# A change to a kernel

A Trainium2 kernel in Tile for eight cores. Each change is traced through the code before it is run; then its result is given, and at the end why.

## The inputs

From the reference program:

~~~python
D_MODEL = 1024
BATCH = 1
SEQ = 512
DEPTH = 2
CHUNK = 64
QBLOCK = 128
HEAD_DIM = 64
HEADS_A = 8
HEADS_B = 8
WIDTH_A = HEADS_A * HEAD_DIM
WIDTH_B = HEADS_B * HEAD_DIM
D_MIX = WIDTH_A + WIDTH_B
IDX_HEADS = 8
IDX_DIM = 64
TOPK_MAX = 256
N_BUCKETS = 32
MAX_DISTANCE = 128
ALPHA = (2.0 * DEPTH) ** 0.25
DN_BETA = (8.0 * DEPTH) ** -0.25
LN_EPS = 1e-5
SPLIT_SIZES = (WIDTH_A, WIDTH_A, WIDTH_A, WIDTH_A,
               WIDTH_B, WIDTH_B, WIDTH_B, WIDTH_B,
               IDX_HEADS * IDX_DIM, IDX_DIM, IDX_HEADS)
N_IN = int(sum(SPLIT_SIZES))
SPLIT_POINTS = tuple(int(v) for v in np.cumsum(SPLIT_SIZES)[:-1])
V_COLS = ((2 * WIDTH_A, 3 * WIDTH_A), (4 * WIDTH_A + 2 * WIDTH_B, 4 * WIDTH_A + 3 * WIDTH_B))
kernel_name = "hybrid_stickbreak_dsa_deepnorm"
_drawn_inputs = setup_float32
def setup_float32(seed: int = 0) -> dict:
    key = jax.random.key(0)
    k_x, k_in, k_out, k_g, k_b, k_rb = jax.random.split(key, 6)
    x = jax.random.normal(k_x, (BATCH, SEQ, D_MODEL), jnp.float32)
    col_scale = np.ones((N_IN,), np.float32)
    for lo, hi in V_COLS:
        col_scale[lo:hi] = DN_BETA
    w_in = (jax.random.normal(k_in, (DEPTH, D_MODEL, N_IN), jnp.float32)
            * (D_MODEL ** -0.5) * jnp.asarray(col_scale))
    w_out = jax.random.normal(k_out, (DEPTH, D_MIX, D_MODEL), jnp.float32) * (D_MIX ** -0.5) * DN_BETA
    ln_g = 1.0 + 0.02 * jax.random.normal(k_g, (DEPTH, D_MODEL), jnp.float32)
    ln_b = 0.02 * jax.random.normal(k_b, (DEPTH, D_MODEL), jnp.float32)
    rel_bias = 0.5 * jax.random.normal(k_rb, (N_BUCKETS, HEADS_B), jnp.float32)
    return {"x": x, "w_in": w_in, "w_out": w_out, "ln_g": ln_g, "ln_b": ln_b,
            "rel_bias": rel_bias}
def setup_float32(seed=0):
    import zlib
    import numpy as np
    out = dict(_drawn_inputs(seed))
    spreads = {}
    factors = {'rel_bias': 6.778}
    for name, (base, spread) in spreads.items():
        noise = np.random.default_rng([zlib.crc32(name.encode()), seed]).standard_normal(out[name].shape)
        drawn = base * np.exp(spread * noise) if base else spread * noise
        out[name] = __import__('jax').numpy.asarray(drawn.astype(out[name].dtype))
    for name, factor in factors.items():
        out[name] = (out[name] * factor).astype(out[name].dtype)
    return out
def setup_inputs():
    return {k: jnp.asarray(v).astype(jnp.bfloat16) for k, v in setup_float32(0).items()}
~~~

## The kernel

This version passes the check below. Parts that the changes do not touch are left out, as marked.

~~~python
import math
import numpy as np
import ml_dtypes
import concourse.bass as bass
from concourse import mybir
BF = mybir.dt.bfloat16
F32 = mybir.dt.float32
ALU = mybir.AluOpType
AF = mybir.ActivationFunctionType
AX = mybir.AxisListType
ALPHA = (2.0 * 2) ** 0.25
NEG = -1.0e30
NCORE = 8
TOPK = 128
# ... lines 15 to 42 stand in the diff
def _bucket_ranges():
    return [8, 12, 16, 23, 32, 46, 64, 91]
def _bucket(rel):
    n = abs(rel)
    if n < 8:
        b = n
    else:
        b = 7 + sum(n >= e for e in _bucket_ranges())
    return b + (16 if rel > 0 else 0)
def _constants():
    p = np.arange(128)
    ident = np.eye(128)
    i2 = (p[:, None] % 64 == np.arange(64)[None, :]).astype(np.float32)
    tril = -(p[:, None] >= p[None, :]).astype(np.float32)
    nones = -np.ones((128, 128))
    smask = NEG * (p[:, None] >= p[None, :])
    cst = np.concatenate([ident, i2, -i2, tril, nones, smask], axis=1).astype(ml_dtypes.bfloat16)
    onehot = np.zeros((32, 1024), np.float32)
    for i in range(1023):
        onehot[_bucket(i - 511), i] = 1.0
    tie = (0x8D00 + np.arange(512)).astype(np.uint16).view(ml_dtypes.bfloat16)
    pen = np.empty((NCORE, 512), ml_dtypes.bfloat16)
    for c in range(NCORE):
# ... lines 66 to 84 stand in the diff
    x, w_in, w_out = ins["x"], ins["w_in"], ins["w_out"]
    ln_g, ln_b, rel_bias = ins["ln_g"], ins["ln_b"], ins["rel_bias"]
    out = outs[0]
    cst_np, onehot_np, pen_np = _constants()
    cst_d = nc.inline_tensor(cst_np, name="cst_const")
# ... lines 90 to 96 stand in the diff
    groups = [list(range(NCORE))]
    with tc.sbuf_pool(name="cp", bufs=1) as cp, tc.sbuf_pool(name="wp", bufs=1) as wp, \
            tc.sbuf_pool(name="sp", bufs=1) as sp, \
            tc.psum_pool(name="pp", bufs=1) as pp:
        def bank(i, shape, dtype, name):
            return pp.tile(shape, dtype, name=name, tag=f"bank{i}")
        nc.scalar.preload_act_table_set("natural_log_exp_and_others")
        xr = cp.tile([128, 512], BF, name="xr")
        for hf in range(2):
            (nc.sync if hf == 0 else nc.scalar).dma_start(
                out=xr[64 * hf:64 * hf + 64, :], in_=x[0, bass.ds(pid * 64, 64), 512 * hf:512 * hf + 512])
        idt = cp.tile([128, 256], BF, name="idt")
        nc.gpsimd.dma_start(out=idt[:], in_=cst_d[:, 0:256])
        ident, i2 = idt[:, 0:128], idt[:, 128:192]
        wix, wh, wo = [], [], []
        for l in range(2):
            wix.append(wp.tile([128, 8, 584], BF, name=f"wix{l}"))
            wh.append(wp.tile([128, 8, 4, 2, 64], BF, name=f"wh{l}"))
# ... lines 115 to 121 left out
        def load_idx(l):
            if l == 0:
                yield nc.sync.dma_start(out=wix[l][:, :, 512:584], in_=wv[l][:, :, 4608:4680])
                for h in range(2):
                    yield nc.sync.dma_start(out=wix[l][:, 4 * h:4 * h + 4, 0:512], in_=wv[l][:, 4 * h:4 * h + 4, 4096:4608])
            else:
                for h in range(4):
                    yield nc.sync.dma_start(out=wix[l][:, 2 * h:2 * h + 2, :], in_=wv[l][:, 2 * h:2 * h + 2, 4096:4680])
        def load_heads(l, which):
            for i in which:
                for ab in range(2):
                    yield nc.sync.dma_start(out=wh[l][:, :, i, ab, :],
                                            in_=wv[l][:, :, bass.ds(pid * 64 + (ab * 2048 + i * 512), 64)])
        def load_out(l):
            for k in (4, 5, 6, 7, 0, 1, 2, 3):
                yield nc.sync.dma_start(out=wo[l][:, k, :], in_=ov[l][:, k, :])
        list(load_idx(0))
        rb = cp.tile([32, 8], BF, name="rb")
        oh = cp.tile([32, 576], BF, name="oh")
        cst = cp.tile([128, cst_np.shape[1] - 256], BF, name="cst")
# ... lines 142 to 150 stand in the diff
            for t, src in ((grow[l], ln_g), (brow[l], ln_b)):
                for hf in range(2):
                    yield nc.sync.dma_start(out=t[64 * hf:64 * hf + 64, :],
                                            in_=src[l, 512 * hf:512 * hf + 512].partition_broadcast(64))
        def load_const(which):
            if which == 0:
# ... lines 157 to 163 stand in the diff
        def load_bias():
            src = bass.AP(tensor=scr[:, :].tensor, offset=0, ap=[[1, 64], [576, 8], [1, 512]])
            nc.sync.dma_start(out=kTa[0:64], in_=src)
        def later_loads(first, depth, *groups):
            paced = []
            for g in groups:
                for ld in g:
                    after(ld, paced[-depth] if len(paced) >= depth else first)
                    paced.append(ld)
        def after_bias(copies):
            nc.scalar.dma_start(out=scr[:, :], in_=copies[1][0])
            load_bias()
        after_step = {
            (0, "dsb"): after_bias,
            (0, "qg"): lambda ins: later_loads(ins, 4, load_norm(0), load_out(0)),
            (0, "oa"): lambda ins: later_loads(ins, 4, load_idx(1), load_heads(1, (1, 0))),
            (1, "qg"): lambda ins: later_loads(ins, 3, load_out(1), load_norm(1)),
        }
        qz = cp.tile([128, 512], BF, name="qz")
        nc.gpsimd.memset(qz[64:128], 0.0)
        warm = cp.tile([128, 512], BF, name="warm")
        nc.vector.memset(warm[:], 1.0)
        ones1 = cp.tile([1, 64], BF, name="ones1")
        nc.gpsimd.memset(ones1[:], 1.0)
        epst = cp.tile([128, 1], F32, name="epst")
        nc.gpsimd.memset(epst[:], 1e-5 / ALPHA ** 2)
        qbd = []
        for l in range(2):
            t = cp.tile([128, 4, 128], BF, name=f"qbd{l}")
            nc.gpsimd.memset(t[:], 0.0)
            qbd.append(t)
        lna = cp.tile([128, 1], F32, name="lna")
        nc.gpsimd.memset(lna[:], -math.log(ALPHA))
        def spare(l):
            return [b for b in range(1, 8) if l < 0 or b not in BANKS[l]["yr"]]
        def keep_warm(n, b):
            if n:
                t = bank(b, [128, 512], F32, "idle")
# ... lines 202 to 208 stand in the diff
        gBa = [cp.tile([128, 8, 64], BF, name=f"gBa{l}") for l in range(2)]
        mAa = [cp.tile([64, 8, 64], BF, name=f"mAa{l}") for l in range(2)]
# ... lines 211 to 225 stand in the diff
                def exchange(dst, src, full, sm):
                    inc = cc.remote_dma_broadcast_einops(dst, src, remote_sem=sm, rearrange="R P S F -> S P R F")
# ... lines 228 to 236 stand in the diff
                    for k in range(2):
                        nc.tensor.transpose(tp[:, k, :], hn[:, 256 * q + 128 * k:256 * q + 128 * k + 128], ident)
# ... lines 239 to 256 stand in the diff
                else:
                    later_loads(kio_copy, 4, load_heads(1, (3, 2)))
                psw = bank(free[3], [128, 8], F32, "psw")
                rows = [hTo[:, (k % 4) // 2, 2 * (k // 4) + k % 2, :] for k in range(8)]
                for k in range(8):
                    for hh in range(2):
                        nc.tensor.matmul(psw[64 * hh:64 * hh + 64, :], lhsT=rows[k], rhs=wix[l][:, k, 576:584],
                                         start=(k == 0), stop=(k == 7))
                psq = bank(free[0], [128, 4, 64], F32, "psq")
                for h in range(2):
                    for j in range(4):
                        for k in range(4 * h, 4 * h + 4):
                            nc.tensor.matmul(psq[:, j, :], lhsT=wix[l][:, k, 128 * j:128 * j + 128], rhs=rows[k],
                                             start=(j == 0 and k == 0), stop=(j == 3 and k == 7))
                    keep_warm(FILL[l][1][h], free[4])
                for hh in range(2):
                    s = slice(64 * hh, 64 * hh + 64)
                    nc.scalar.copy(qbd[l][s, :, s], psq[s, :, :])
                w4 = sp.tile([128, 4], BF, name="w4")
                for hh in range(2):
                    s = slice(64 * hh, 64 * hh + 64)
                    nc.vector.tensor_copy(w4[s, :], psw[s, hh::2])
                dg = sp.tile([128, 4, 64], BF, name="dg")
                nc.vector.tensor_tensor(out=dg[:], in0=i2.unsqueeze(1).to_broadcast([128, 4, 64]),
                                        in1=w4[:].unsqueeze(2).to_broadcast([128, 4, 64]), op=ALU.mult)
                sa = bank(0, [128, 256], F32, "sa")
                sb = sp.tile([128, 512], F32, name="sb")
                def score(j, weights, terms):
                    for hf in range(2):
                        nc.tensor.matmul(sa[64 * hf:64 * hf + 64, :], lhsT=weights, rhs=terms[:, hf::2],
                                         start=(j < 0), stop=(j == 3))
                score(-1, ones1[:], pen)
                steps = {}
                def step(f):
                    steps[f.__name__] = f
                    return f
                def steps_of(name, keys):
                    def add(f):
                        for k in keys:
                            steps[f"{name}{k}"] = lambda k=k: f(k)
                        return f
                    return add
# ... lines 299 to 301 left out
                @steps_of("zp", range(4))
                def _(j):
                    zp[j] = opened(f"zp{j}", [128, 512])
                    nc.tensor.matmul(zp[j][:], lhsT=qbd[l][:, j, :], rhs=kia[l][:].rearrange("p r f -> p (r f)"),
                                     start=True, stop=True)
                @steps_of("rl", range(4))
# ... lines 308 to 312 left out
                steps_of("sc", range(4))(lambda j: score(j, dg[:, j, :], rl[j]))
                steps_of("fx", range(6))(lambda i: keep_warm(2, BANKS[l][f"fx{i}"]))
                steps["fw"] = lambda: keep_warm(FILL[0][4], BANKS[0]["fw"])
                @step
                def bps():
                    P["bps"] = [bank(b, [8, 288], F32, "bps") for b in BANKS[l]["bps"]]
                    for hf in range(2):
                        nc.tensor.matmul(P["bps"][hf][:], lhsT=rb[:], rhs=oh[:, 288 * hf:288 * hf + 288], start=True,
                                         stop=True)
                @step
                def dsb():
                    t = cp.tile([8, 576], BF, name="dsb")
                    last = [nc.scalar.copy(t[:, 288 * hf:288 * hf + 288], P["bps"][hf][:]) for hf in range(2)][1]
                    return last, (t[:],)
                l1 = sp.tile([128, 4, 8], F32, name="l1")
                l2 = sp.tile([128, 4, 8], F32, name="l2")
                wk = sp.tile([128, 4, 64], F32, name="wk")
                qs = sp.tile([128, 2], F32, name="qs")
                guess = sp.tile([128, 1], F32, name="guess")
                ge = sp.tile([128, 512], BF, name="ge")
                cnt = sp.tile([128, 1], F32, name="cnt")
                jc = sp.tile([128, 512], BF, name="jc")
                cand = sp.tile([128, 512], F32, name="cand")
                idx = sp.tile([128, 1], F32, name="idx")
                pick = sp.tile([128, 24], F32, name="pick")
                hit = sp.tile([128, 1], F32, name="hit")
                near = sp.tile([128, 24], F32, name="near")
                hj = sp.tile([1, 64], F32, name="hj")
                miss = sp.tile([1, 1], F32, name="miss")
                val = sp.tile([128, 1], F32, name="val")
                pj = sp.tile([128, 24], F32, name="pj")
                vsw = sp.tile([128, 1], F32, name="vsw")
                thr = sp.tile([128, 1], F32, name="thr")
                mpen = sp.tile([128, 512], BF, name="mpen")
                sbp = sp.tile([128, 512], F32, name="sbp")
                P = {}
                @step
                def S1():
                    for i in range(4):
                        nc.vector.max(out=l1[:, i, :], in_=sa[:, i::4])
                @step
                def S2():
                    for i in range(4):
                        nc.vector.match_replace(out=wk[:, i, :], in_to_replace=l1[:, i, :], in_values=sa[:, i::4],
                                                imm_value=3 * NEG)
                @step
                def sbc():
                    for sg_ in range(2):
                        for hf in range(2):
                            nc.scalar.mul(sb[64 * sg_:64 * sg_ + 64, 256 * hf:256 * hf + 256],
                                          sa[64 * hf:64 * hf + 64, :], 1.0 - 2.0 * sg_)
                @step
# ... lines 365 to 371 stand in the diff
                        nc.vector.max(out=l2[:, i, :], in_=wk[:, i, :])
                @step
                def QS():
                    nc.vector.tensor_reduce(out=qs[:], in_=l2[:, :, 3::4].rearrange("p s c -> p c s"), axis=AX.X,
                                            op=ALU.add)
                @step
                def tg():
                    P["tg"] = opened("tg", [128, 1])
                    nc.tensor.matmul(P["tg"][:], lhsT=w12, rhs=qs[:, 0:1], start=True, stop=False)
                    nc.tensor.matmul(P["tg"][:], lhsT=w16, rhs=qs[:, 1:2], start=False, stop=True)
                @steps_of("gues", "s")
                def _(k):
                    nc.vector.tensor_scalar(out=guess[:], in0=P["tg"][:], scalar1=selc[:, 1:2], scalar2=selc[:, 2:3],
                                            op0=ALU.max, op1=ALU.min)
                @steps_of("g", "e")
                def _(k):
                    nc.vector.tensor_scalar(out=ge[:], in0=sb[:], scalar1=guess[:, 0:1], scalar2=None, op0=ALU.is_ge)
                @steps_of("cn", "t")
                def _(k):
                    nc.scalar.activation(jc[:], ge[:], AF.Copy, accum_out=cnt[:])
                @steps_of("can", "d")
                def _(k):
                    nc.vector.scalar_tensor_tensor(out=cand[:], in0=ge[:], scalar=-FAR, in1=sb[:], op0=ALU.mult,
                                                   op1=ALU.add)
                @steps_of("id", "x")
                def _(k):
                    nc.vector.tensor_scalar(out=idx[:], in0=cnt[:], scalar1=-1.0, scalar2=selc[:, 0:1], op0=ALU.mult,
                                            op1=ALU.add)
                @steps_of("pic", "k")
                def _(k):
                    nc.vector.tensor_scalar(out=pick[:], in0=ranks, scalar1=idx[:, 0:1], scalar2=0.0, op0=ALU.is_equal,
                                            op1=ALU.add, accum_out=hit[:])
                @steps_of("p", (1, 2, 3, 4, 5))
                def _(k):
                    i = 8 * ((k - 1) // 2)
                    if k % 2:
                        nc.vector.max(out=near[:, i:i + 8], in_=cand[:])
                    else:
                        nc.vector.match_replace(out=cand[:], in_to_replace=near[:, i:i + 8], in_values=cand[:],
                                                imm_value=-3.0e38)
                @step
                def hp():
                    P["hp"] = opened("hp", [1, 64])
                    nc.tensor.matmul(P["hp"][:], lhsT=hit[:], rhs=iif[:, 0:64], start=True, stop=True)
                @steps_of("h", "j")
                def _(k):
                    nc.vector.tensor_scalar(out=hj[:], in0=P["hp"][:], scalar1=1.0 / 1024, scalar2=0.0,
                                            op0=ALU.not_equal, op1=ALU.add, accum_out=miss[:])
                @steps_of("va", "l")
                def _(k):
                    nc.vector.scalar_tensor_tensor(out=pj[:], in0=pick[:], scalar=1.0, in1=near[:], op0=ALU.mult,
                                                   op1=ALU.mult, accum_out=val[:])
                @steps_of("vs", "w")
                def _(k):
                    nc.vector.tensor_copy(vsw[0:64, :], val[64:128, :])
                    nc.vector.tensor_copy(vsw[64:128, :], val[0:64, :])
                @steps_of("th", "r")
                def _(k):
                    nc.vector.scalar_tensor_tensor(out=thr[:], in0=val[:], scalar=vsw[:, 0:1], in1=selc[:, 3:4],
                                                   op0=ALU.subtract, op1=ALU.mult)
                @steps_of("I", "f")
                def _(k):
                    missed = nc.vector.value_load(miss[:].bitcast(mybir.dt.int32))
                    with tc.If(missed > 0):
                        lst = sp.tile([128, 128], F32, name="lst")
                        wa = sp.tile([128, 256], F32, name="wa")
                        for i in range(16):
                            m8 = lst[:, 8 * i:8 * i + 8]
                            cur = sa if i == 0 else wa
                            nc.vector.max(out=m8, in_=cur[:])
                            if i < 15:
                                nc.vector.match_replace(out=wa[:], in_to_replace=m8, in_values=cur[:],
                                                        imm_value=3 * NEG)
                        lsw = sp.tile([128, 128], F32, name="lsw")
                        nc.vector.tensor_copy(lsw[0:64, :], lst[64:128, :])
                        nc.vector.tensor_copy(lsw[64:128, :], lst[0:64, :])
                        nc.vector.tensor_tensor(out=lst[:], in0=lst[:], in1=lsw[:, ::-1], op=ALU.max)
                        nc.vector.tensor_reduce(out=thr[:], in_=lst[:], axis=AX.X, op=ALU.min)
                        nc.vector.tensor_scalar(out=thr[:], in0=thr[:], scalar1=0.5 * NEG, scalar2=None, op0=ALU.max)
                @steps_of("mpe", "n")
                def _(k):
                    nc.vector.tensor_scalar(out=mpen[:], in0=sbp[:], scalar1=thr[:, 0:1], scalar2=NEG,
                                            op0=ALU.is_lt, op1=ALU.mult)
# ... lines 455 to 466 stand in the diff
                eg = sp.tile([128, 512], F32, name="eg")
                sg = sp.tile([128, 8, 64], BF, name="sg")
                gB = sp.tile([128, 4, 64], BF, name="gB")
# ... lines 470 to 482 stand in the diff
                        P["v"] = opened("v0", [128, 4, 128])
# ... lines 484 to 495 stand in the diff
                def eg2():
                    nc.scalar.activation(eg[:], eg[:], AF.Ln, bias=1.0)
# ... lines 498 to 506 stand in the diff
                        nc.gpsimd.tensor_copy(gB[64 * hh:64 * hh + 64, :, :], gBa[l][64:128, hh::2, :])
                spl, at, lns = {}, {}, {}
                for b in range(4):
                    lns[b] = sp.tile([128, 512], F32, name=f"ab{b}")
                    spl[b] = sp.tile([128, 512], BF, name=f"spl{b}")
                    at[b] = sp.tile([128, 512], BF, name=f"at{b}")
                def stick(key, b, stop):
                    n = 512 - 128 * b
                    P[key] = opened(key, [128, 512])
                    nc.tensor.matmul(P[key][:, 0:n], lhsT=kT[:, 128 * b:128 * b + 128], rhs=qz[:, 128 * b:],
                                     start=True, stop=False)
                    nc.tensor.matmul(P[key][:, 0:128], lhsT=ident, rhs=spen, start=False, stop=stop)
                    return n
                steps_of("za", range(4))(lambda b: stick(f"za{b}", b, True))
                steps_of("e", range(4))(lambda b: nc.scalar.activation(
                    lns[b][:, 0:512 - 128 * b], P[f"za{b}"][:, 0:512 - 128 * b], AF.Exp))
                steps_of("c", range(4))(lambda b: nc.gpsimd.tensor_scalar(
                    out=lns[b][:, 0:512 - 128 * b], in0=lns[b][:, 0:512 - 128 * b], scalar1=CAP, scalar2=None,
                    op0=ALU.min))
                steps_of("l", range(4))(lambda b: nc.scalar.activation(
                    lns[b][:, 0:512 - 128 * b], lns[b][:, 0:512 - 128 * b], AF.Ln, bias=1.0))
                steps_of("sp", range(4))(lambda b: nc.vector.tensor_tensor(
                    out=spl[b][:, 0:512 - 128 * b], in0=P[f"za{b}"][:, 0:512 - 128 * b],
                    in1=lns[b][:, 0:512 - 128 * b], op=ALU.max))
                @steps_of("zb", range(4))
                def _(b):
                    n = stick(f"zb{b}", b, False)
                    for b2 in range(b, 4):
                        nc.tensor.matmul(P[f"zb{b}"][:, 128 * (b2 - b):n], lhsT=tril if b2 == b else nones,
                                         rhs=spl[b2][:, 0:512 - 128 * b2], start=False, stop=(b2 == 3))
                steps_of("at", range(4))(lambda b: nc.scalar.activation(
                    at[b][:, 0:512 - 128 * b], P[f"zb{b}"][:, 0:512 - 128 * b], AF.Exp))
                @step
                def oa():
                    P["oa"] = opened("oa", [64, 512])
                    for b in range(4):
# ... lines 543 to 555 stand in the diff
                @steps_of("lg", range(4))
                def _(j):
                    P[f"lg{j}"] = opened(f"lg{j}", [128, 512])
                    for hh in range(2):
                        nc.tensor.matmul(P[f"lg{j}"][64 * hh:64 * hh + 64, :], lhsT=qBa[:, 2 * j + hh, :],
                                         rhs=kTa[:, 2 * j + hh, :], start=True, stop=True)
                steps_of("nx", range(4))(lambda j: nc.vector.tensor_tensor_reduce(
                    out=lm[j][:], in0=P[f"lg{j}"][:], in1=mpen[:], scale=-1.0, scalar=3.0e38, op0=ALU.add, op1=ALU.min,
                    accum_out=nmx[j][:]))
# ... lines 565 to 579 stand in the diff
                    for b in range(4):
                        for hh in range(2):
                            s = slice(64 * hh, 64 * hh + 64)
                            nc.tensor.matmul(P[f"op{j}"][s, :], lhsT=vBa[l][:, 2 * j + hh, 64 * b:64 * b + 64],
                                             rhs=pT[j][:, b, s], start=(b == 0), stop=(b == 3))
                steps_of("mB", range(4))(lambda j: nc.vector.tensor_tensor(
                    out=mB[j][:], in0=P[f"op{j}"][:], in1=gB[:, j, :], op=ALU.mult))
                y, added = [], []
                @step
                def yr():
                    for q in range(2):
                        y.append(bank(BANKS[l]["yr"][q], [128, 256], F32, f"y{q}"))
                        nc.tensor.matmul(y[q][:], lhsT=ident, rhs=hn[:, 256 * q:256 * q + 256], start=True, stop=False)
                def out_proj(k, m):
                    added.append(k)
                    for q in range(2):
                        for hf in range(2):
                            o = 512 * hf + 256 * q
                            nc.tensor.matmul(y[q][64 * hf:64 * hf + 64, :], lhsT=m, rhs=wo[l][:, k, o:o + 256],
                                             start=False, stop=(len(added) == 8))
                steps_of("yB", range(4))(lambda j: out_proj(4 + j, mB[j][:]))
                steps_of("y", "A")(lambda _: [out_proj(k, mA4[:, k, :]) for k in range(4)])
                for name in ORDER[l]:
                    done = steps[name]()
# ... lines 604 to 608 left out
                for q in range(2):
                    nc.scalar.activation(jk[:, 256 * q:256 * q + 256], y[q][:], AF.Square, accum_out=st[:, 2 + q:3 + q])
                    nc.vector.tensor_reduce(out=st[:, 1 - q:2 - q], in_=y[1 - q][:], axis=AX.X, op=ALU.add)
                pst = bank(spare(l)[0], [128, 4], F32, "pst")
                nc.tensor.matmul(pst[:], lhsT=iif, rhs=st[:], start=True, stop=True)
                keep_warm(FILL[l][3], spare(l)[4])
                mv = sp.tile([128, 2], F32, name="mv")
                nc.vector.tensor_reduce(out=mv[:], in_=pst[:].rearrange("p (a b) -> p a b", b=2), axis=AX.X, op=ALU.add)
                nv = sp.tile([128, 1], F32, name="nv")
                nc.vector.scalar_tensor_tensor(out=nv[:], in0=mv[:, 0:1], scalar=mv[:, 0:1], in1=mv[:, 1:2],
                                               op0=ALU.mult, op1=ALU.subtract)
                lv = sp.tile([128, 1], F32, name="lv")
                nc.scalar.activation(lv[:], nv[:], AF.Ln, scale=-1.0, bias=epst[:, 0:1])
                rstd = sp.tile([128, 1], F32, name="rstd")
                nc.scalar.activation(rstd[:], lv[:], AF.Exp, scale=-0.5)
                yo = sp.tile([128, 512], BF, name="yo", bufs=2)
                t = sp.tile([128, 512], F32, name="t")
                for q in range(2):
                    c = slice(256 * q, 256 * q + 256)
                    nc.vector.scalar_tensor_tensor(out=t[:, c], in0=y[q][:], scalar=mv[:, 0:1], in1=grow[l][:, c],
                                                   op0=ALU.subtract, op1=ALU.mult)
                for q in range(2):
                    c = slice(256 * q, 256 * q + 256)
# ... lines 632 to 640 stand in the diff
                    o = 512 * hf + 256 * q
                    (nc.sync if hf == 0 else nc.scalar).dma_start(
                        out=out[0, :, o:o + 256].rearrange("(s r) c -> r s c", r=64), in_=fin[q][64 * hf:64 * hf + 64])
~~~

## The check

Each version is built for the chip and then run in the instruction-level simulator with its race detector on. The run must end, and the outputs must be finite and agree with the reference within bounds. A version can fail by a data race, a semaphore race, a deadlock, NaN or inf, wrong values, a read of memory that it has not written, or a refusal by the build. The simulator fills memory that was never written with NaN and refuses most reads of bytes that still belong to an earlier tile. Tile gives a tile its slot at its first write; tiles of one tag take their slots in the order in which the code first writes them, while other ready work may be reordered; a deadlock over slots is found when the kernel is built.

## Change 1, to the kernel above

~~~diff
--- before.py
+++ after.py
@@ -15,28 +15,34 @@
 CAP = 2.0 ** 60
 FAR = 2.0 ** 101
 ORDER = [t.split() for t in (
-    "yr zp0 zp1 rl0 zp2 rl1 zp3 rl2 sc0 rl3 sc1 sc2 sc3 fw S1 S2 pk0 S3 sbc QS bps tg dsb pk1 guess sbq ge cand "
-    "pq0 cnt p1 kT pq1 idx pick p2 XkT hp qg p3 pg0 qz XqB hj p4 za3 za1 p5 e3 za2 e1 pg1 c3 val c1 vsw l3 thr e2 "
-    "za0 If eg1 sp3 v0 c2 e0 mpen lg2 l1 v1 c0 gc nx2 v2 l2 sp1 ex2 lg0 sp2 v3 cg l0 rs2 zb2 ps2 v sp0 zb3 pt2 "
-    "at2 zb1 at3 XvB pT2 eg2 nx0 zb0 at1 sg lg1 at0 lg3 nx1 ex0 XgB oa nx3 ex1 fx0 mA ex3 fx1 rs1 rs0 XmA ps0 op2 "
-    "rs3 ps1 gcp pt0 ps3 pt1 pT0 pt3 mB2 pT1 op0 pT3 yB2 mB0 op1 op3 mB1 acp yB0 mB3 yB1 yB3 yA",
-    "pq0 zp2 zp0 rl2 zp1 zp3 rl0 rl1 pq1 rl3 sc0 qg sc1 sc2 sc3 pk0 qz S1 XqB S2 pk1 S3 sbc QS tg kT v0 guess sbq "
-    "XkT ge za3 za1 cand za0 e3 za2 e1 pg0 c3 p1 e2 cnt c1 p2 pg1 l3 e0 sp3 p3 c2 l1 idx lg3 p4 c0 lg2 l2 v1 eg1 "
-    "p5 v2 gc sp2 v3 cg pick l0 sp1 hp v val zb2 sp0 zb1 at2 vsw XvB hj eg2 thr zb0 If mpen at1 zb3 sg nx3 yr at0 "
-    "lg1 nx2 at3 lg0 ex3 oa XgB nx1 ex2 fx0 mA ex1 fx1 nx0 XmA fx2 rs2 rs1 rs3 ex0 ps2 fx3 gcp ps3 ps1 pt2 rs0 "
-    "pt3 ps0 pT2 pt1 pT3 pt0 pT1 acp op2 pT0 op3 mB2 op1 op0 yB2 mB0 yA mB1 mB3 yB3 yB0 yB1",
+    "yr zp1 zp0 rl1 zp2 rl0 zp3 rl2 rl3 sc0 sc1 sc2 sc3 fw S1 S2 pk0 S3 sbc bps QS tg dsb sbq pk1 guess ge pq0 "
+    "cand cnt pq1 pq2 p1 pq3 idx pick pk2 p2 qg pk3 qz XqB hp kT pg0 hj p3 XkT za3 za2 e3 za0 p4 e2 c3 za1 e0 pg1 "
+    "p5 c2 e1 pg2 l3 c1 pg3 sp3 l2 val vsw zb3 sp2 eg1 thr c0 zb2 If at3 gc lg3 mpen at2 lg0 l1 lg1 nx3 v0 cg l0 "
+    "sp1 v1 ex3 nx1 v2 sp0 v3 eg2 rs3 zb0 ps3 nx0 v sg pt3 ex1 zb1 XvB pT3 XgB at0 rs1 lg2 ps1 at1 nx2 ex0 oa ex2 "
+    "rs0 fx0 ps0 gcp oae fx1 rs2 ps2 pt0 XmA pt1 pT0 pt2 pT1 op3 op0 mB3 op1 pT2 yB3 mB1 mB0 op2 yB1 mB2 yB0 acp "
+    "yB2 yA",
+    "pk0 zp2 zp1 rl2 zp0 rl1 zp3 rl0 pq0 rl3 sc0 sc1 sc2 sc3 pq1 S1 pq2 S2 pq3 S3 sbc pk1 QS pk2 qg pk3 sbq tg kT "
+    "pg0 guess qz ge pg1 cand cnt za1 za0 za2 e1 idx pg2 p1 e0 XkT XqB c1 pg3 pick e2 p2 hp eg1 za3 c2 p3 v0 e3 "
+    "gc hj v1 p4 c3 l2 v2 c0 sp2 l3 l1 v3 sp3 p5 lg2 v sp1 zb3 cg zb2 l0 val zb1 vsw at2 thr sp0 at3 lg0 at1 XvB "
+    "If zb0 eg2 mpen nx2 yr at0 sg lg3 nx0 lg1 ex2 oa nx3 ex0 XgB fx0 rs2 nx1 oae fx1 ps2 ex3 rs0 fx2 XmA ps0 pt2 "
+    "ex1 rs3 pt0 ps3 fx3 gcp pT0 pT2 pt3 rs1 ps1 op0 pT3 op2 pt1 mB0 acp mB2 op3 pT1 yB2 yB0 mB3 op1 yB3 mB1 yA "
+    "yB1",
 )]
 BANKS = (
-    dict(zp0=5, zp1=4, zp2=3, zp3=2, bps=(3, 4), fw=2, pk0=2, tg=5, pq0=4, pg0=3, hp=2, za3=4, zb3=2, za2=5,
-         zb2=5, za1=2, zb1=0, za0=1, zb0=2, v0=0, lg0=4, pt0=0, op0=0, lg1=4, pt1=4, op1=4, lg2=4, pt2=3,
-         op2=2, lg3=0, pt3=3, op3=3, fx0=4, fx1=0, yr=(7, 6), oa=2),
-    dict(zp0=5, zp1=4, zp2=6, zp3=3, pk0=3, tg=7, pq0=7, pg0=2, hp=2, za3=7, zb3=0, za2=6, zb2=6, za1=3,
-         zb1=3, za0=5, zb0=2, v0=4, lg0=4, pt0=1, op0=1, lg1=3, pt1=3, op1=3, lg2=1, pt2=0, op2=0, lg3=7,
-         pt3=4, op3=4, fx0=1, fx1=3, fx2=0, fx3=4, yr=(6, 5), oa=0),
+    dict(zp0=4, zp1=5, zp2=3, zp3=2, bps=(2, 4), fw=2, pk0=3, tg=5, pq0=4, pg0=5, hp=2, za3=3, zb3=3, za2=2,
+         zb2=2, za1=1, zb1=2, za0=4, zb0=4, v0=2, lg0=0, pt0=4, op0=4, lg1=5, pt1=5, op1=5, lg2=5, pt2=2,
+         op2=2, lg3=3, pt3=5, op3=0, fx0=4, fx1=5, yr=(7, 6), oa=2),
+    dict(zp0=4, zp1=5, zp2=6, zp3=3, pk0=7, tg=3, pq0=2, pg0=4, hp=5, za3=6, zb3=7, za2=7, zb2=4, za1=2,
+         zb1=2, za0=3, zb0=3, v0=1, lg0=7, pt0=3, op0=4, lg1=6, pt1=6, op1=6, lg2=6, pt2=4, op2=3, lg3=4,
+         pt3=7, op3=4, fx0=7, fx1=4, fx2=3, fx3=6, yr=(0, 2), oa=3),
 )
-PT_DVE = ((0, 1, 2), (0, 3))
-SG_DVE, QZ_DVE = (1, 0), (0, 0)
-KQ = ((0, 1, 4, 5), (2, 3, 6, 7))
+ENGINE = (
+    dict(pT0="DVE", pT1="DVE", pT2="DVE", pT3="DVE", sg="DVE", qz="DVE", ps0="DVE", ps1="POOL", ps2="DVE",
+         ps3="DVE", sbq="POOL", acp="DVE"),
+    dict(pT0="DVE", pT1="DVE", pT2="ACT", pT3="DVE", sg="POOL", qz="ACT", ps0="DVE", ps1="DVE", ps2="DVE",
+         ps3="DVE", sbq="POOL", acp="POOL"),
+)
+KQ = ((0, 1), (4, 5), (2, 3), (6, 7))
 FILL = ((9, (3, 1), 4, 7, 4), (0, (0, 0), 0, 0, 0))
 def input_shard_spec():
     return {}
@@ -66,19 +72,13 @@
         pen[c] = tie
         pen[c, 64 * (c + 1):] = NEG
     return cst, onehot.astype(ml_dtypes.bfloat16), pen
-def _constants_f32():
-    p = np.arange(128)
-    same = (p[:, None] % 64 == p[None, :] % 64).astype(np.float32)
-    sign = np.where(p < 64, 1.0, -1.0)[None, :]
-    rank = np.broadcast_to(np.arange(1, 25), (128, 24))
-    return np.concatenate([same / 1024, same * sign * (1.125 / 8), same * sign * (-0.125 / 8), rank],
-                          axis=1).astype(np.float32)
 def _select_consts():
-    o = np.empty((NCORE, 128, 4), np.float32)
+    o = np.empty((NCORE, 128, 28), np.float32)
+    o[:, :, 4:] = np.arange(1, 25)
     for c in range(NCORE):
         k = min(TOPK, 64 * (c + 1))
-        o[c, :64] = (k, 0.5 * NEG, 3.0e38, 1.0)
-        o[c, 64:] = (513 - k, -3.0e38, -0.5 * NEG, -1.0)
+        o[c, :64, :4] = (k, 0.5 * NEG, 3.0e38, 1.0)
+        o[c, 64:, :4] = (513 - k, -3.0e38, -0.5 * NEG, -1.0)
     return o
 def kernel(tc, ins, outs):
     nc = tc.nc
@@ -90,7 +90,6 @@
     onehot_d = nc.inline_tensor(onehot_np, name="onehot_const")
     pen_d = nc.inline_tensor(pen_np, name="pen_const")
     scr = nc.dram_tensor("bias_scratch", (8, 576), BF)
-    f32_d = nc.inline_tensor(_constants_f32(), name="f32_const")
     flip_d = nc.inline_tensor(np.tile(np.eye(64)[::-1], (1, 8)).astype(ml_dtypes.bfloat16), name="flip_const")
     sel_d = nc.inline_tensor(_select_consts(), name="select_const")
     pid = nc.partition_id()
@@ -142,9 +141,12 @@
         tril, nones, spen = [cst[:, 128 * i:128 * i + 128] for i in range(3)]
         pen = cp.tile([1, 512], BF, name="pen")
         nc.scalar.dma_start(out=pen[:], in_=pen_d[bass.ds(pid, 1), :])
-        f32c = cp.tile([128, 408], F32, name="f32c")
-        iif, w16, w12, ranks = f32c[:, 0:128], f32c[:, 128:256], f32c[:, 256:384], f32c[:, 384:408]
-        selc = cp.tile([128, 4], F32, name="selc")
+        f32c = cp.tile([128, 384], F32, name="f32c")
+        iif, w16, w12 = f32c[:, 0:128], f32c[:, 128:256], f32c[:, 256:384]
+        for i, by in enumerate((1 / 1024, 1 / 1024, 1.125 / 8, -1.125 / 8, -0.125 / 8, 0.125 / 8)):
+            nc.gpsimd.tensor_scalar(out=f32c[:, 64 * i:64 * i + 64], in0=i2, scalar1=by, scalar2=None, op0=ALU.mult)
+        selc = cp.tile([128, 28], F32, name="selc")
+        ranks = selc[:, 4:28]
         grow = [cp.tile([128, 512], BF, name=f"grow{l}") for l in range(2)]
         brow = [cp.tile([128, 512], BF, name=f"brow{l}") for l in range(2)]
         def load_norm(l):
@@ -157,7 +159,6 @@
                 yield nc.sync.dma_start(out=oh[:], in_=onehot_d[:, bass.ds(448 - 64 * pid, 576)])
                 yield nc.sync.dma_start(out=rb[:], in_=rel_bias[:, :])
                 yield nc.sync.dma_start(out=selc[:], in_=sel_d[bass.ds(pid, 1)].rearrange("o p c -> (o p) c"))
-                yield nc.sync.dma_start(out=f32c[:], in_=f32_d[:, :])
             else:
                 yield nc.sync.dma_start(out=cst[:], in_=cst_d[:, 256:])
                 yield nc.sync.dma_start(out=qBa[0:64].rearrange("p s f -> p (s f)"), in_=flip_d[:, :])
@@ -202,7 +203,7 @@
                 for _ in range(n):
                     nc.tensor.matmul(t[:], lhsT=warm[:, 0:128], rhs=warm[:], start=True, stop=True)
         kia = [cp.tile([128, 8, 64], BF, name=f"kia{l}") for l in range(2)]
-        hT = [[cp.tile([128, 8, 4, 64], BF, name=f"hT{l}{h}") for h in range(2)] for l in range(2)]
+        hT = [[cp.tile([128, 8, 2, 64], BF, name=f"hT{l}{i}") for i in range(4)] for l in range(2)]
         kTa = cp.tile([128, 8, 512], BF, name="kTa")
         vBa = [cp.tile([128, 8, 256], BF, name=f"vBa{l}") for l in range(2)]
         qBa = cp.tile([128, 8, 64], BF, name="qBa")
@@ -211,15 +212,16 @@
         fin = [cp.tile([128, 8, 256], BF, name=f"fin{q}") for q in range(2)]
         shared = []
         for l in range(2):
-            shared += [kia[l][:], hT[l][0][:], hT[l][1][:], vBa[l][:], gBa[l][:], mAa[l][:]]
+            shared += [kia[l][:], *(t[:] for t in hT[l]), vBa[l][:], gBa[l][:], mAa[l][:]]
         shared += [kTa[64:128], qBa[64:128], fin[0][:], fin[1][:]]
         order = {mybir.EngineType.PE, mybir.EngineType.DVE, mybir.EngineType.Activation, mybir.EngineType.Pool,
                  mybir.EngineType.SP}
-        with tc.collective(replica_groups=groups, shared_outs=shared, sems=18) as cc, \
+        ENG = {"DVE": nc.vector, "POOL": nc.gpsimd}
+        with tc.collective(replica_groups=groups, shared_outs=shared, sems=22) as cc, \
                 tc.manual_schedule(engines=order):
             hn = xr
             for l in range(2):
-                sem = cc.sems[8 * l:8 * l + 8]
+                sem = cc.sems[10 * l:10 * l + 10]
                 def gather(dst, src, sm):
                     inc = cc.remote_dma_broadcast_einops(dst, src, remote_sem=sm, repeat="R p f -> S p R f")
                     return lambda full: cc.wait_inc(sm, inc, acquire=[full])
@@ -228,9 +230,10 @@
                     cc.wait_inc(sm, inc, acquire=[full])
                 hTo = sp.tile([128, 2, 4, 64], BF, name="hTo", bufs=2)
                 free = spare(l - 1)
-                def gather_rows(q):
-                    gather(hT[l][q][:].rearrange("p r k f -> p r (k f)"), hTo[:, q].rearrange("p k f -> p (k f)"),
-                           sem[1 + 5 * q])(hT[l][q][:])
+                def gather_rows(q, h):
+                    i = 2 * q + h
+                    gather(hT[l][i][:].rearrange("p r k f -> p r (k f)"),
+                           hTo[:, q, 2 * h:2 * h + 2].rearrange("p k f -> p (k f)"), sem[1 + i])(hT[l][i][:])
                 keep_warm(FILL[l][0], free[4])
                 for q in range(2):
                     tp = bank(free[q], [128, 2, 128], BF, f"tp{q}")
@@ -239,18 +242,18 @@
                     (nc.scalar.copy if q == 0 else nc.vector.tensor_copy)(
                         hTo[:, q].rearrange("p (h k) r -> p k h r", h=2), tp[:].rearrange("p k (h r) -> p k h r", h=2))
                     if q == 0 and l == 1:
-                        gather_rows(0)
+                        gather_rows(0, 0)
                 ps = bank(free[2], [128, 64], F32, "kips")
                 for q in range(2):
                     for j in range(4):
                         for hh in range(2):
-                            nc.tensor.matmul(ps[64 * hh:64 * hh + 64, :], lhsT=wix[l][:, KQ[q][j], 512:576],
+                            nc.tensor.matmul(ps[64 * hh:64 * hh + 64, :], lhsT=wix[l][:, KQ[2 * q + j // 2][j % 2], 512:576],
                                              rhs=hTo[:, q, j, :], start=(q + j == 0), stop=(q + j == 4))
                 kio = sp.tile([128, 64], BF, name="kio")
                 kio_copy = nc.vector.tensor_copy(kio[:], ps[:])
                 gather(kia[l][:], kio[:], sem[0])(kia[l][:])
-                for q in range(l, 2):
-                    gather_rows(q)
+                for i in range(l, 4):
+                    gather_rows(i // 2, i % 2)
                 if l == 0:
                     later_loads(kio_copy, 7, load_heads(0, (1,)), load_const(0), load_heads(0, (0,)), load_const(1),
                                 load_heads(0, (3, 2)))
@@ -365,7 +368,11 @@
                 def sbq():
                     for half in range(2):
                         for hf in range(2):
-                            nc.scalar.copy(sbp[64 * half:64 * half + 64, hf::2], sa[64 * hf:64 * hf + 64, :])
+                            if ENGINE[l]["sbq"] == "ACT":
+                                nc.scalar.copy(sbp[64 * half:64 * half + 64, hf::2], sa[64 * hf:64 * hf + 64, :])
+                            else:
+                                nc.gpsimd.tensor_copy(sbp[64 * half:64 * half + 64, hf::2],
+                                                      sb[0:64, 256 * hf:256 * hf + 256])
                 @step
                 def S3():
                     for i in range(4):
@@ -455,12 +462,20 @@
                 def project(key, i, h):
                     if h == 0:
                         P[key] = opened(f"{key}0", [128, 512])
-                    for j in range(4):
+                    for j in range(2):
                         nc.tensor.matmul(P[key][:], lhsT=wh[l][:, KQ[h][j], i, :, :].rearrange("p a c -> p (a c)"),
                                          rhs=hT[l][h][:, :, j, :], start=(h + j == 0), stop=(h + j == 4))
-                steps_of("pk", (0, 1))(lambda h: project("pk", 1, h))
-                steps_of("pq", (0, 1))(lambda h: project("pq", 0, h))
-                steps_of("pg", (0, 1))(lambda h: project("pg", 3, h))
+                steps_of("pk", range(4))(lambda h: project("pk", 1, h))
+                steps_of("pq", range(4))(lambda h: project("pq", 0, h))
+                steps_of("pg", range(4))(lambda h: project("pg", 3, h))
+                def copy_on(name, out, in_):
+                    e = ENGINE[l][name]
+                    return nc.scalar.copy(out, in_) if e == "ACT" else ENG[e].tensor_copy(out, in_)
+                def scale_on(name, out, in_, by):
+                    e = ENGINE[l][name]
+                    if e == "ACT":
+                        return nc.scalar.mul(out, in_, by)
+                    return ENG[e].tensor_scalar(out=out, in0=in_, scalar1=by, scalar2=None, op0=ALU.mult)
                 kT = sp.tile([128, 512], BF, name="kT")
                 qg = sp.tile([128, 512], BF, name="qg")
                 v = sp.tile([128, 2, 4, 64], BF, name="v")
@@ -470,13 +485,11 @@
                 mA = sp.tile([64, 8, 64], BF, name="mA")
                 mA4 = sp.tile([128, 4, 64], BF, name="mA4")
                 steps["kT"] = lambda: nc.scalar.copy(kT[:], P["pk"][:])
-                steps["XkT"] = lambda: gather(kTa[64:128], kT[64:128, :], sem[2])(kTa[64:128])
+                steps["XkT"] = lambda: gather(kTa[64:128], kT[64:128, :], sem[5])(kTa[64:128])
                 steps["qg"] = lambda: nc.scalar.mul(qg[64:128], P["pq"][64:128], 0.125)
                 steps["XqB"] = lambda: exchange(qBa[64:128], qg[64:128].rearrange("p (s f) -> p s f", f=64), qBa[64:128],
-                                                sem[3])
-                steps["qz"] = lambda: (nc.vector.tensor_scalar(
-                    out=qz[0:64], in0=P["pq"][0:64], scalar1=0.125, scalar2=None, op0=ALU.mult) if QZ_DVE[l]
-                    else nc.scalar.mul(qz[0:64], P["pq"][0:64], 0.125))
+                                                sem[6])
+                steps["qz"] = lambda: scale_on("qz", qz[0:64], P["pq"][0:64], 0.125)
                 @steps_of("v", range(4))
                 def _(b2):
                     if b2 == 0:
@@ -484,12 +497,12 @@
                     for k in range(8):
                         for b1 in range(2):
                             nc.tensor.matmul(P["v"][64 * b1:64 * b1 + 64, b2, :],
-                                             lhsT=hT[l][k // 4][:, 2 * b2 + b1, k % 4, :],
-                                             rhs=wh[l][:, KQ[k // 4][k % 4], 2, :, :].rearrange("p a c -> p (a c)"),
+                                             lhsT=hT[l][k // 2][:, 2 * b2 + b1, k % 2, :],
+                                             rhs=wh[l][:, KQ[k // 2][k % 2], 2, :, :].rearrange("p a c -> p (a c)"),
                                              start=(k == 0), stop=(k == 7))
                 steps["v"] = lambda: nc.scalar.copy(v[:].rearrange("p a b d -> p b a d"),
                                                     P["v"][:].rearrange("p b (a d) -> p b a d", a=2))
-                steps["XvB"] = lambda: gather(vBa[l][:], v[:, 1].rearrange("p b d -> p (b d)"), sem[4])(vBa[l][:])
+                steps["XvB"] = lambda: gather(vBa[l][:], v[:, 1].rearrange("p b d -> p (b d)"), sem[7])(vBa[l][:])
                 steps["eg1"] = lambda: nc.scalar.activation(eg[:], P["pg"][:], AF.Exp, scale=-1.0)
                 steps["cg"] = lambda: nc.gpsimd.tensor_scalar(out=eg[:], in0=eg[:], scalar1=CAP, scalar2=None, op0=ALU.min)
                 @step
@@ -498,9 +511,9 @@
                     nc.scalar.activation(eg[:], eg[:], AF.Exp, scale=-1.0, bias=lna[:, 0:1])
                 gc = sp.tile([128, 512], BF, name="gc")
                 steps["gc"] = lambda: nc.scalar.copy(gc[:], P["pg"][:])
-                steps["sg"] = lambda: (nc.vector if SG_DVE[l] else nc.gpsimd).tensor_tensor(
+                steps["sg"] = lambda: ENG[ENGINE[l]["sg"]].tensor_tensor(
                     out=sg[:].rearrange("p s f -> p (s f)"), in0=gc[:], in1=eg[:], op=ALU.mult)
-                steps["XgB"] = lambda: exchange(gBa[l][64:128], sg[64:128], gBa[l][:], sem[7])
+                steps["XgB"] = lambda: exchange(gBa[l][:], sg[:], gBa[l][:], sem[9])
                 @step
                 def gcp():
                     for hh in range(2):
@@ -543,13 +556,13 @@
                         last = nc.tensor.matmul(P["oa"][:, 128 * b:512], lhsT=v[:, 0, b, :], rhs=at[b][:, 0:512 - 128 * b],
                                          start=(b == 0), stop=(b == 3))
                     return last
-                steps["mA"] = lambda: nc.vector.tensor_tensor(
-                    out=mA[:], in0=P["oa"][:].rearrange("p (s f) -> p s f", f=64), in1=sg[0:64], op=ALU.mult)
-                steps["XmA"] = lambda: exchange(mAa[l][:], mA[:], mAa[l][:], sem[5])
+                steps["oae"] = lambda: nc.scalar.copy(mA[:], P["oa"][:].rearrange("p (s f) -> p s f", f=64))
+                steps["XmA"] = lambda: exchange(mAa[l][:], mA[:], mAa[l][:], sem[8])
                 @step
                 def acp():
                     for hh in range(2):
-                        nc.gpsimd.tensor_copy(mA4[64 * hh:64 * hh + 64, :, :], mAa[l][:, hh::2, :])
+                        ENG[ENGINE[l]["acp"]].tensor_tensor(out=mA4[64 * hh:64 * hh + 64, :, :], in0=mAa[l][:, hh::2, :],
+                                                            in1=gBa[l][0:64, hh::2, :], op=ALU.mult)
                 nmx, lm, pr, pT, sm, rs, mB = [[sp.tile(shape, dt_, name=f"{n}{j}") for j in range(4)] for n, shape, dt_ in (
                     ("nmx", [128, 1], F32), ("lm", [128, 512], F32), ("pr", [128, 512], BF), ("pT", [128, 4, 128], BF),
                     ("sm", [128, 1], F32), ("rs", [128, 1], F32), ("mB", [128, 64], BF))]
@@ -565,15 +578,13 @@
                 steps_of("ex", range(4))(lambda j: nc.scalar.activation(
                     pr[j][:], lm[j][:], AF.Exp, scale=-1.0, bias=nmx[j][:, 0:1], accum_out=sm[j][:]))
                 steps_of("rs", range(4))(lambda j: nc.vector.reciprocal(rs[j][:], sm[j][:]))
-                steps_of("ps", range(4))(lambda j: nc.vector.tensor_scalar(
-                    out=pr[j][:], in0=pr[j][:], scalar1=rs[j][:, 0:1], scalar2=None, op0=ALU.mult))
+                steps_of("ps", range(4))(lambda j: scale_on(f"ps{j}", pr[j][:], pr[j][:], rs[j][:, 0:1]))
                 @steps_of("pt", range(4))
                 def _(j):
                     P[f"pt{j}"] = opened(f"pt{j}", [128, 4, 128], BF)
                     for b in range(4):
                         nc.tensor.transpose(P[f"pt{j}"][:, b, :], pr[j][:, 128 * b:128 * b + 128], ident)
-                steps_of("pT", range(4))(lambda j: (nc.vector.tensor_copy if j in PT_DVE[l] else nc.scalar.copy)(
-                    pT[j][:], P[f"pt{j}"][:]))
+                steps_of("pT", range(4))(lambda j: copy_on(f"pT{j}", pT[j][:], P[f"pt{j}"][:]))
                 @steps_of("op", range(4))
                 def _(j):
                     P[f"op{j}"] = opened(f"op{j}", [128, 64])
@@ -632,9 +643,9 @@
                     nc.vector.scalar_tensor_tensor(out=yo[:, c], in0=t[:, c], scalar=rstd[:, 0:1], in1=brow[l][:, c],
                                                    op0=ALU.mult, op1=ALU.add)
                     if l == 1:
-                        inc = cc.remote_dma_broadcast_einops(fin[q][:], yo[:, c], remote_sem=cc.sems[16 + q],
+                        inc = cc.remote_dma_broadcast_einops(fin[q][:], yo[:, c], remote_sem=cc.sems[20 + q],
                                                              repeat="R p f -> S p R f")
-                        cc.wait_inc(cc.sems[16 + q], inc, acquire=[fin[q][:]])
+                        cc.wait_inc(cc.sems[20 + q], inc, acquire=[fin[q][:]])
                 hn = yo
             for q in range(2):
                 for hf in range(2):
~~~

### Trace

1. The hunks in order.
- ORDER, BANKS: new step order and PSUM tags `bank0` to `bank7`. ENGINE replaces PT_DVE, SG_DVE and QZ_DVE. KQ goes from two fours to four pairs.
- `_constants_f32`, `f32_d` and its load go. `f32c` becomes 384 columns computed from `i2`; `selc` becomes 28 columns and carries `ranks`.
- `hT`: four tiles [128, 8, 2, 64] per layer. `shared`, `sems=22`, ten semaphores per layer, `gather_rows(q, h)`.
- `kips` index, `project`, and the v projection follow KQ.
- `sbq` may read `sb` on Pool; `qz`, `sg`, `ps`, `pT`, `acp` take their engine from ENGINE.
- `XgB` sends all 128 partitions. `mA` becomes the plain copy `oae`; the gate is applied in `acp`.
- `fin` uses semaphores 20 and 21.

2. Do the chunks still match? `hTo[:, q]` slot 2h+k receives `tp[:, k, h·64+r]`, which is column chunk 4h+2q+k. q=0 gives 0,1,4,5; q=1 gives 2,3,6,7. `gather_rows(q,h)` sends slots 2h and 2h+1 into i=2q+h: i=0 holds (0,1), i=1 (4,5), i=2 (2,3), i=3 (6,7). That is KQ exactly. In kips, q=0 j=2 reads KQ[1][0]=4 and q=1 j=3 reads KQ[3][1]=7, both right. v at k=5 takes `hT[l][2][..., 1]` with KQ[2][1]=3, a match.

3. Does `stop=(h + j == 4)` still fit with j in 0..1 and h in 0..3? h=0 j=0 starts. The sums are 0,1; 1,2; 2,3; 3,4. Only h=3 j=1 stops, and it is the last matmul. Both orders run the numbered parts upward: in layer 0, pk0, pk1, pk2, pk3, then kT; pq3 precedes qg; pg3 precedes eg1. The flags hold.

4. Are all rows sent, and are semaphores distinct? Layer 0 runs i=0,1,2,3. Layer 1 sends (0,0) after the q=0 copy, then i=1,2,3. The indices are kia 0, rows 1 to 4, XkT 5, XqB 6, XvB 7, XmA 8, XgB 9. Layer 1 uses 10 to 19 and the output 20 and 21, so 22 in all. No semaphore has two uses. Each send directly precedes its own wait, so a cross-core cycle does not form from the printed lines.

5. Constants. `i2[p,f]` is 1 where p%64==f. Two copies over 1024 give the old `same/1024`. The pair ±1.125/8 gives w16 and -0.125/8, +0.125/8 gives w12, signs by column half as before. All are exact in fp32. The Pool operands are SBUF, and `idt` is loaded before them. `selc[:, 0:4]` keeps its old values; columns 4:28 hold 1..24, which are the ranks. Bytes: 24 fp32 columns move from `f32c` to `selc`, while four 2048-byte `hT` tiles replace two of 4096. SBUF does not grow materially.

6. PSUM tags, layer 0: does a new tile open before the last reader of the old one?
- Bank 2: zp3/rl3, fw, bps/dsb, hp/hj, za2/sp2, zb2/at2, v0/v, zb1/at1, oa/oae, pt2/pT2, op2/mB2. Tight places: `at2 lg0 l1 lg1 nx3 v0`, `v sg pt3 ex1 zb1`, `oae` before pt2.
- Bank 3: zp2/rl2, pk/kT, za3/sp3, zb3/at3, lg3/nx3.
- Bank 4: zp0/rl0, bps/dsb, pq/qz, za0/sp0, zb0/at0, fx0, pt0/pT0, op0/mB0.
- Bank 5: zp1/rl1, tg/guess, pg/gc, lg1/nx1, pt3/pT3, lg2/nx2, fx1, pt1/pT1, op1/mB1.
- Bank 1 has za1 after psq.
- Bank 0: `sa` is read inside `If`; lg0 comes after it, then op3 after nx0.
Every opening follows the last read.

7. Layer 1.
- Bank 0: sa until If, then y0 from `yr`, after `If zb0 eg2 mpen nx2`.
- Bank 1: psq, v0/v.
- Bank 2: pq/qz, za1/sp1, zb1/at1, y1. `at1 XvB If ... yr` is in order.
- Bank 3: zp3/rl3, tg/guess, za0/sp0, zb0/at0, oa/oae, fx2, pt0/pT0, op2/mB2.
- Bank 4: zp0/rl0, pg/gc, zb2/at2, lg3/nx3, fx1, pt2/pT2, op0/mB0, op3.
- Bank 5: zp1/rl1, hp/hj.
- Bank 6: zp2/rl2, za3/sp3, lg2/nx2, lg1/nx1, fx3, pt1/pT1, op1.
- Bank 7: pk/kT, za2/sp2, zb3/at3, lg0/nx0, fx0, pt3/pT3.
`spare(1)` is 1,3,4,5,6,7, so indices 0 and 4 exist and avoid the y banks. No reversed lifetime appears. `opened` is left out; its use of BANKS is taken from the names.

8. Data order. zb0 needs all spl tiles: layer 0 has `sp1 ... sp0 ... zb0`; layer 1 has sp2, sp3, sp1, sp0, then zb0. zb3 comes after sp3, and zb2 after sp3 and sp2, in both. oa follows v and all four at. mpen precedes every nx, sbq precedes mpen, thr precedes If. XqB and XkT precede the first lg. gcp follows XgB, each mB follows gcp, XvB precedes op. No read precedes its writer.

9. Is `sbq` on Pool legal and equal? The Trainium skill's PSUM page says GpSimd cannot touch PSUM; here the source is `sb[0:64, 256*hf:...]`, SBUF. `sbc` with sg_=0 wrote it as 1.0·sa for each hf, in fp32, and precedes sbq in both orders. Nothing writes `sb` afterwards, since cand has its own tile. The same numbers reach `sbp[.., hf::2]`.

10. Other engines. Pool gets layer 0 ps1 (pr and rs, SBUF), layer 1 sg (gc, eg) and acp (mAa, gBa): all SBUF. The PSUM sources pq and pt stay on DVE or ACT. Layer 0 acp on DVE has both inputs starting at partition 0; the Vector page's hang needs inputs in different quadrants, so it is not such an instruction. The write to partitions 64 up from 0 concerns the output only.

11. The moved gate. Formerly core R multiplied its own 512 rows by `sg[0:64]` and then sent them. Now `mAa[:, R, f]` holds head R's plain output for the receiver's rows and `gBa[0:64, R, f]` holds head R's gate for the same rows, through the same rearrange. Their product is the old value with one more bf16 rounding. Who writes `gBa[0:64]`? `exchange(gBa[l][:], sg[:], gBa[l][:], sem[9])`, whose wait acquires the full tile; acp follows both XgB and XmA. sg is complete before XgB, oae before XmA. yA follows acp.

12. Cross-core reuse: kTa and qBa are overwritten in layer 1. A sender's layer 1 kT and qg need hT rows from every core, and those rows depend on y, hence on that core's layer 0 lg reads. gBa, mAa and hT are per layer. `mA` as send source is rewritten by ACT in layer 1 through a tracked tile.

13. Weighing: chunk map, flags, semaphore indices, tag lifetimes and operand placement all close. The riskiest new access is acp's read of `gBa[l][0:64]`, formerly never written; the full-tile `XgB` exchange with its acquire closes it. What remains is the unseen helper lines and the extra rounding, which should be small. The forecast is a pass.

Verdict before the run: it passes the check (chance of passing: 88 in 100).

### Result

The version passed the check.

## Why change 1 passed

A near version read memory that it had not written, or went out of bounds:

~~~text
concourse.bass_interp.WorkerFailure: Worker process crashed during simulation: 1 (exit code 1), 2 (exit code 1), 3 (exit code 1), 4 (exit code 1), 5 (exit code 1), 6 (exit code 1), 7 (exit code 1), 8 (exit code 1)
Worker 1 raised RuntimeError: Attempt to read data for sbuf tensor sb_970 (id: 146) accessed memory that's potentially conflicting with
- sb_309 (line 286, id: 55)
(The other workers' errors are in this exception's `raised`, and on stderr.)
~~~

From that version to this one:

~~~diff
--- before.py
+++ after.py
@@ -16,29 +16,29 @@
 FAR = 2.0 ** 101
 ORDER = [t.split() for t in (
-    "zp1 zp0 rl1 zp2 rl0 zp3 rl2 rl3 sc0 sc1 sc2 sc3 fw S1 S2 pk0 S3 sbc bps QS pk1 dsb tg sbq pq0 guess ge pq1 "
-    "cand cnt pq2 pq3 idx p1 pk2 qg p2 pk3 XqB qz pg0 kT p3 XkT za3 za2 pick e3 za0 p4 e2 c3 za1 e0 pg1 c2 p5 e1 "
-    "pg2 l3 c1 pg3 sp3 l2 val sp2 hp eg1 zb3 vsw zb2 c0 thr at3 hj gc If lg2 lg3 at2 mpen lg1 l1 v0 cg nx2 l0 v1 "
-    "sp1 ex2 v2 sp0 v3 eg2 rs2 nx1 zb0 nx3 v sg ps2 zb1 at0 pt2 at1 yr XvB XgB pT2 ex1 lg0 oa ex3 rs1 nx0 fx0 oae "
-    "ps1 fx1 rs3 ex0 ps3 XmA pt1 gcp pt3 pT1 rs0 pT3 ps0 op1 op3 op2 mB1 mB3 pt0 mB2 yB2 pT0 yB1 acp yB3 op0 yA "
-    "mB0 yB0",
-    "pk0 pq0 zp0 zp1 rl0 zp2 rl1 zp3 rl2 pq1 rl3 sc0 sc1 sc2 sc3 pq2 S1 pq3 S2 pk1 qg S3 sbq pk2 sbc QS pk3 qz tg "
-    "kT v0 guess ge za3 za2 cand e3 za1 e2 za0 XkT XqB c3 cnt pg0 p1 c2 e0 pg1 idx p2 l3 pg2 c0 e1 sp3 l2 pg3 p3 "
-    "zb3 sp2 eg1 v1 p4 c1 at3 l0 v2 pick p5 gc lg3 cg v3 sp0 l1 lg1 v sp1 hp zb2 val hj XvB vsw zb0 eg2 thr If "
-    "mpen zb1 at2 sg at0 nx1 yr at1 lg2 nx3 lg0 ex1 XgB oa ex3 rs1 nx0 fx0 ps1 oae fx1 rs3 ps3 ex0 nx2 fx2 XmA "
-    "gcp pt3 rs0 ex2 pt1 ps0 fx3 pT1 pT3 pt0 rs2 ps2 op1 pT0 pt2 mB1 op0 pT2 yB1 acp op3 mB0 op2 mB3 yB0 mB2 yB3 "
+    "yr zp1 zp0 rl1 zp2 rl0 zp3 rl2 rl3 sc0 sc1 sc2 sc3 fw S1 S2 pk0 S3 sbc bps QS tg dsb sbq pk1 guess ge pq0 "
+    "cand cnt pq1 pq2 p1 pq3 idx pick pk2 p2 qg pk3 qz XqB hp kT pg0 hj p3 XkT za3 za2 e3 za0 p4 e2 c3 za1 e0 pg1 "
+    "p5 c2 e1 pg2 l3 c1 pg3 sp3 l2 val vsw zb3 sp2 eg1 thr c0 zb2 If at3 gc lg3 mpen at2 lg0 l1 lg1 nx3 v0 cg l0 "
+    "sp1 v1 ex3 nx1 v2 sp0 v3 eg2 rs3 zb0 ps3 nx0 v sg pt3 ex1 zb1 XvB pT3 XgB at0 rs1 lg2 ps1 at1 nx2 ex0 oa ex2 "
+    "rs0 fx0 ps0 gcp oae fx1 rs2 ps2 pt0 XmA pt1 pT0 pt2 pT1 op3 op0 mB3 op1 pT2 yB3 mB1 mB0 op2 yB1 mB2 yB0 acp "
     "yB2 yA",
+    "pk0 zp2 zp1 rl2 zp0 rl1 zp3 rl0 pq0 rl3 sc0 sc1 sc2 sc3 pq1 S1 pq2 S2 pq3 S3 sbc pk1 QS pk2 qg pk3 sbq tg kT "
+    "pg0 guess qz ge pg1 cand cnt za1 za0 za2 e1 idx pg2 p1 e0 XkT XqB c1 pg3 pick e2 p2 hp eg1 za3 c2 p3 v0 e3 "
+    "gc hj v1 p4 c3 l2 v2 c0 sp2 l3 l1 v3 sp3 p5 lg2 v sp1 zb3 cg zb2 l0 val zb1 vsw at2 thr sp0 at3 lg0 at1 XvB "
+    "If zb0 eg2 mpen nx2 yr at0 sg lg3 nx0 lg1 ex2 oa nx3 ex0 XgB fx0 rs2 nx1 oae fx1 ps2 ex3 rs0 fx2 XmA ps0 pt2 "
+    "ex1 rs3 pt0 ps3 fx3 gcp pT0 pT2 pt3 rs1 ps1 op0 pT3 op2 pt1 mB0 acp mB2 op3 pT1 yB2 yB0 mB3 op1 yB3 mB1 yA "
+    "yB1",
 )]
 BANKS = (
-    dict(zp0=6, zp1=7, zp2=5, zp3=4, bps=(4, 6), fw=4, pk0=5, tg=7, pq0=6, pg0=7, hp=5, za3=5, zb3=2, za2=6,
-         zb2=6, za1=3, zb1=0, za0=4, zb0=4, v0=6, lg0=3, pt0=3, op0=3, lg1=0, pt1=0, op1=0, lg2=2, pt2=6,
-         op2=6, lg3=1, pt3=2, op3=2, fx0=6, fx1=2, yr=(4, 1), oa=0),
-    dict(zp0=5, zp1=4, zp2=3, zp3=2, pk0=7, tg=2, pq0=6, pg0=5, hp=4, za3=2, zb3=2, za2=7, zb2=7, za1=3,
-         zb1=0, za0=4, zb0=3, v0=6, lg0=5, pt0=2, op0=2, lg1=5, pt1=6, op1=6, lg2=6, pt2=3, op2=3, lg3=2,
-         pt3=3, op3=6, fx0=2, fx1=3, fx2=0, fx3=0, yr=(7, 4), oa=0),
+    dict(zp0=4, zp1=5, zp2=3, zp3=2, bps=(2, 4), fw=2, pk0=3, tg=5, pq0=4, pg0=5, hp=2, za3=3, zb3=3, za2=2,
+         zb2=2, za1=1, zb1=2, za0=4, zb0=4, v0=2, lg0=0, pt0=4, op0=4, lg1=5, pt1=5, op1=5, lg2=5, pt2=2,
+         op2=2, lg3=3, pt3=5, op3=0, fx0=4, fx1=5, yr=(7, 6), oa=2),
+    dict(zp0=4, zp1=5, zp2=6, zp3=3, pk0=7, tg=3, pq0=2, pg0=4, hp=5, za3=6, zb3=7, za2=7, zb2=4, za1=2,
+         zb1=2, za0=3, zb0=3, v0=1, lg0=7, pt0=3, op0=4, lg1=6, pt1=6, op1=6, lg2=6, pt2=4, op2=3, lg3=4,
+         pt3=7, op3=4, fx0=7, fx1=4, fx2=3, fx3=6, yr=(0, 2), oa=3),
 )
 ENGINE = (
-    dict(pT0="ACT", pT1="ACT", pT2="DVE", pT3="DVE", sg="POOL", qz="DVE", ps0="ACT", ps1="DVE", ps2="DVE",
-         ps3="DVE", sbq="ACT", acp="DVE"),
-    dict(pT0="DVE", pT1="DVE", pT2="DVE", pT3="ACT", sg="POOL", qz="DVE", ps0="DVE", ps1="POOL", ps2="DVE",
+    dict(pT0="DVE", pT1="DVE", pT2="DVE", pT3="DVE", sg="DVE", qz="DVE", ps0="DVE", ps1="POOL", ps2="DVE",
+         ps3="DVE", sbq="POOL", acp="DVE"),
+    dict(pT0="DVE", pT1="DVE", pT2="ACT", pT3="DVE", sg="POOL", qz="ACT", ps0="DVE", ps1="DVE", ps2="DVE",
          ps3="DVE", sbq="POOL", acp="POOL"),
 )
~~~

The change lets `sbq` take its data from another buffer. With "ACT" it reads the PSUM tile `sa`; otherwise it runs `nc.gpsimd.tensor_copy` from `sb[0:64, 256 * hf:256 * hf + 256]`. GpSimd cannot access PSUM, by the Trainium skill's PSUM page, so the Pool form has to use the SBUF copy. That creates a dependency on `sbc`, the only step that writes `sb`, and `sb` is a new tile in each layer.

Steps are emitted as ORDER lists them. The passing orders have `S3 sbc bps QS tg dsb sbq` in layer 0 and `S3 sbc pk1 QS pk2 qg pk3 sbq` in layer 1, so `sb` is written before Pool reads it.

The near version has `S3 sbq pk2 sbc` in layer 1 with `sbq="POOL"`. Pool reads the second layer's `sb` before its first write. The message says that a read of `sb_970` hit memory potentially conflicting with `sb_309`, and gives line 286 for the latter. By the hunk offsets, line 286 is `sb = sp.tile([128, 512], F32, name="sb")`. That line makes one tile per layer in a pool with `bufs=1`, so the two are the layer 1 and layer 0 tiles, which share one slot. Its layer 0 has `sbq="ACT"`, and `sbc` comes first there too. The deciding rules are that a tile gets its slot at its first write, and that the simulator refuses most reads of bytes still belonging to an earlier tile, this Pool copy's read of `sb` among them. Both come from the stated check. The near order on a chip: not run.

The trace in hindsight. The forecast was right. Step 9 decided it: it named `sbc` as the writer of `sb[0:64]` and checked that it precedes `sbq` in both orders, exactly the condition the near version breaks. Step 11 rightly closed the other new read, `gBa[l][0:64]`, by the full-tile `XgB`. Recounted: 22 semaphores; `stop` only at h=3, j=1; `f32c` and `selc` together unchanged at 412 columns; `hT` 8192 bytes per layer before and after. Steps 6 and 7 rested on the left-out `opened`. The run settles, for the simulator only, the doubt about that helper and that the extra bf16 rounding stays within the bounds.

To carry over. When a step's engine choice also changes its source buffer, find the step that writes that buffer and check in every layer's order list that it comes before the read, since a tile made anew per layer has no data of its own until then.
